# A change to a kernel

A Trainium2 kernel in raw Bass. Each change is traced through the code before it is run; then its result is given, and at the end why.

## The inputs

From the reference program:

~~~python
D_MODEL = 1024
BATCH = 1
SEQ = 512
DEPTH = 2
DEC_BATCH = 8
DEC_SEQ = 1
PAST_LEN = 256
PAGE_SIZE = 128
N_EVEN = (DEPTH + 1) // 2
N_ODD = DEPTH // 2
D_MIX = D_MODEL
H_A = 4
DV_A = D_MIX // 2 // H_A
DK_A = DV_A // 2
GLA_RANK = 16
GLA_TAU = 16.0
H_B = 4
DK_B = D_MIX // 2 // H_B
DV_B = DK_B
CONV_W = 4
H_C = 8
HD_C = D_MIX // 2 // H_C
D_RNN = D_MIX // 2
H_D = 8
BD_D = D_RNN // H_D
RG_C = 8.0
D_FF = ((8 * D_MODEL // 3 + 255) // 256) * 256
CHUNK = 64
Q_BLOCK = 128
EPS = 1e-6
EVEN_SIZES = (H_A * DK_A, H_A * DK_A, H_A * DV_A, H_A * DV_A, GLA_RANK, 3 * H_B * DK_B, H_B * DV_B, H_B, H_B)
ODD_SIZES = (H_C * HD_C, H_C * HD_C, H_C * HD_C, D_RNN, D_RNN)
D_IN_EVEN = sum(EVEN_SIZES)
D_IN_ODD = sum(ODD_SIZES)
kernel_name = 'hybrid_gla_gdn_stickbreak_rglru_macaron_step'
~~~

The reference program's inputs, by name, type and shape:

~~~text
x_prompt: float32 [1, 512, 1024]
x_sample: float32 [8, 1, 1024]
state_gla: float32 [1, 8, 4, 64, 128]
state_gdn: float32 [1, 8, 4, 128, 128]
state_gdn_conv: float32 [1, 8, 3, 1536]
cache_sb_k: float32 [1, 20, 128, 8, 64]
cache_sb_v: float32 [1, 20, 128, 8, 64]
state_rg_h: float32 [1, 8, 512]
state_rg_conv: float32 [1, 8, 3, 512]
page_table: int32 [8, 2]
ln_ffn: float32 [2, 2, 1024]
ffn_w_gate: float32 [2, 2, 1024, 2816]
ffn_w_up: float32 [2, 2, 1024, 2816]
ffn_w_down: float32 [2, 2, 2816, 1024]
ln_mix_e: float32 [1, 1024]
w_in_e: float32 [1, 1024, 3608]
gla_w_gate: float32 [1, 16, 256]
gla_b_gate: float32 [1, 256]
gla_onorm: float32 [1, 128]
gdn_conv_w: float32 [1, 4, 1536]
gdn_a_log: float32 [1, 4]
gdn_dt_bias: float32 [1, 4]
gdn_onorm: float32 [1, 128]
w_out_e: float32 [1, 1024, 1024]
ln_mix_o: float32 [1, 1024]
w_in_o: float32 [1, 1024, 2560]
sb_bias: float32 [1, 8]
rg_conv_w: float32 [1, 4, 512]
rg_conv_b: float32 [1, 512]
rg_w_a: float32 [1, 8, 64, 64]
rg_b_a: float32 [1, 512]
rg_w_x: float32 [1, 8, 64, 64]
rg_b_x: float32 [1, 512]
rg_lambda: float32 [1, 512]
w_out_o: float32 [1, 1024, 1024]
ln_final: float32 [1024]
~~~

## The kernel

This version passes the check below. Parts that the changes do not touch are left out, as marked.

~~~python
from contextlib import ExitStack
import concourse.bass as bass
from concourse import mybir
F32 = mybir.dt.float32
F32R = mybir.dt.float32r
I32 = mybir.dt.int32
ACT = mybir.ActivationFunctionType
ALU = mybir.AluOpType
AX = mybir.AxisListType
P = 128
EPS = 1e-6
# ... lines 12 to 17 stand in the diff
UNIT = 8
LN_EXP = "natural_log_exp_and_others"
STAGES = [("ffn", 0), ("mix_e", 0), ("ffn", 1), ("ffn", 2), ("mix_o", 0), ("ffn", 3)]
def loop(engine, first, last, body):
    if last - first == 1:
        body(first)
    elif last > first:
        with engine.Fori(first, last) as t:
            body(t)
def build_step(nc, i, o):
    TP = i["x_prompt"].shape[1]
    TS = i["x_sample"].shape[0]
    TOK = TP + TS
# ... lines 31 to 34 left out
    NB = TP // P
    LAYERS = i["ln_ffn"].shape[0]
    HB = i["gdn_a_log"].shape[1]
    HA = i["state_gla"].shape[2]
# ... lines 39 to 41 left out
    HC = i["sb_bias"].shape[1]
    HDC = i["cache_sb_k"].shape[4]
    PAGES = i["page_table"].shape[1]
    POOL = i["cache_sb_k"].shape[1]
    CW = i["gdn_conv_w"].shape[1]
    KR = i["state_rg_h"].shape[2] // P
    HP = HA // 2
    QKV = 3 * HB
# ... lines 50 to 52 left out
    O_TILES = 5 * KR
# ... lines 54 to 80 left out
    KC = HC // 2
    WC = HC * HDC
    O_PARTS = HA + HB if ("mix_e", 0) in STAGES else 0
    assert NB == 4 and TP == 512 and HDC * 2 == P and KC == KR and TS == HC
    SCORE = [(0, TP), (TP, TP - P), (2 * TP, TP - 2 * P), (2 * TP - P, P)]
    SCORES = 2 * TP + 2 * P
# ... lines 87 to 91 left out
    with ctx:
        def sb(name, shape, dt=F32, stack=ctx):
            return stack.enter_context(nc.sbuf_tensor(name, shape, dt))
        def sem(name):
            return ctx.enter_context(nc.semaphore(name))
        ident = sb("ident", [P, P])
        ones = sb("ones", [P, P])
# ... lines 99 to 115 left out
        def banks(n, m):
            return PS[:, n:n + m, :].rearrange("p a b -> p (a b)")
# ... lines 118 to 124 left out
        st = ExitStack()
# ... lines 126 to 128 left out
        st = ExitStack()
# ... lines 130 to 138 left out
        st = ExitStack()
# ... lines 140 to 142 left out
        BQ, BK, BV = 0, HB, 2 * HB
        AQ, AK, AV, AR, BZ = QKV, QKV + HP, QKV + 2 * HP, QKV + 2 * HP + HA, QKV + 2 * HP + 2 * HA
        st = ExitStack()
        oE = sb("oE", [P, E_TILES, TOK], F32R, st)
        st.close()
        st = ExitStack()
# ... lines 149 to 185 left out
        def cut(l):
            if l < 2 * HP:
                return prE[:, AQ + l, 0:TP].rearrange("p (h t) -> p h t", h=HB)
            return dq[:, l - 2 * HP].rearrange("p h t -> p (h t)").rearrange("p (h t) -> p h t", h=HB)
        def tile_pair(n):
            return 3 if n >= GLA_AT + 2 else 2 + n % 2 if n >= QKV else n % 4
        OX, OY, OQ, OK, OV = 0, KR, 2 * KR, 2 * KR + KC, 2 * KR + 2 * KC
        st = ExitStack()
        oO = sb("oO", [P, O_TILES, TOK], F32R, st)
        st.close()
        st = ExitStack()
        prO = sb("prO", [P, O_TILES, TOK], F32, st)
        tailO = sb("tailO", [P, KR, TAIL], F32, st)
# ... lines 199 to 205 stand in the diff
        rawO = sb("rawO", [P, 2, CW - 1 + TOK], F32, rg_at)
        rgR = sb("rgR", [P, KR, TOK], F32, rg_at)
        rgI = sb("rgI", [P, KR, TOK], F32, rg_at)
        rgA = sb("rgA", [P, KR, TOK], F32, rg_at)
        rgT = sb("rgT", [P, KR, TOK], F32, rg_at)
        rg_at.close()
        vtok = sb("vtok", [P, NB, WC], F32, st)
        ktok = sb("ktok", [P, NB, WC], F32, st)
# ... lines 214 to 220 stand in the diff
        own = sb("own", [TS * HC, HC], F32, st)
        of_sample = sb("of_sample", [TS * HC, TS], F32, st)
        st.close()
        shared.close()
# ... lines 225 to 232 stand in the diff
        dif = sb("dif", [P, HB, P], F32, st)
        EG = sb("EG", [P, HB, P], F32, st)
        QKr = sb("QKr", [P, HB, P], F32, st)
# ... lines 236 to 256 left out
        x_loaded = [sem(f"x_loaded{n}") for n in range(XG)]
        p_loaded, s_loaded = sem("p_loaded"), sem("s_loaded")
        consts = sem("consts")
        setup_t, prm_ready = sem("setup_t"), sem("prm_ready")
        w_loaded = [sem(f"w_loaded{n}") for n in range(STAGE_SLOTS)]
        hi_ready, lo_ready, unit_done = sem("hi_ready"), sem("lo_ready"), sem("unit_done")
        x_ready, sq_ready, ssum_zero, ssum_added = sem("x_ready"), sem("sq_ready"), sem("ssum_zero"), sem("ssum_added")
        norm_sum, ln_ready, rstd_ready = sem("norm_sum"), sem("ln_ready"), sem("rstd_ready")
        h_hi, h_lo = sem("h_hi"), sem("h_lo")
        gate_read, gate_ready, up_read, prod_ready, act_hi, act_lo = (
            sem(n) for n in "gate_read gate_ready up_read prod_ready act_hi act_lo".split())
        y_row, stored = sem("y_row"), sem("stored")
        y_t, SETUP_T = setup_t, 4 + KD
        y_ready, PRM_READY = prm_ready, 6
        e_free, e_loaded, e_consts = sem("e_free"), sem("e_loaded"), sem("e_consts")
        small_part = sem("small_part")
        pe_read, conv_step, silu_e = sem("pr_read_e"), sem("conv_step_e"), sem("silu_e")
        dve_chain, act_chain = sem("dve_chain"), sem("act_chain")
        gla_z, gla_sp, gla_r, gdn_sp, gates = (sem(n) for n in ("gla_z", "gla_sp", "gla_r", "gdn_sp", "gates"))
        hn_sq, hn_sum, hn_rn, hn_done = sem("hn_sq"), sem("hn_sum"), sem("hn_rn"), sem("hn_done")
        tail_row, tail_stored, e_stored = sem("tail_row"), sem("tail_stored"), sem("e_stored")
        col_t, col_ready = sem("col_t"), sem("col_ready")
        (ga_exp, ga_dif, ga_fac, ga_fac2, ga_att, ga_attc, ga_mask, ga_vt, ga_vtc, ga_kdt, ga_kdtc, ga_o, ga_oc,
         ga_s, ga_sc) = (sem("ga_" + n) for n in
            "exp dif fac fac2 att attc mask vt vtc kdt kdtc o oc s sc".split())
        (gb_bc, gb_eg, gb_dif, gb_rel, gb_kq, gb_qkr, gb_dt0, gb_lm, gb_dm, gb_kv, gb_ks, gb_vb, gb_d0, gb_d0c, gb_t1, gb_t1c,
         gb_dd, gb_ddc, gb_wt, gb_vn, gb_vnc, gb_o, gb_oc, gb_s, gb_sc, gb_qg, gb_c1) = (
            sem("gb_" + n) for n in ("bc eg dif rel kq qkr dt0 lm dm kv ks vb d0 d0c t1 t1c dd ddc wt vn vnc o oc "
                                     "s sc qg c1").split())
        (sa_bc, sa_eg, sa_zero, sa_diag, sa_ks, sa_ksc, sa_kst, sa_qk, sa_vn, sa_r, sa_rc, sa_b, sa_kv, sa_st, sa_o) = (
            sem("sa_" + n) for n in "bc eg zero diag ks ksc kst qk vn r rc b kv st o".split())
        o_hi, o_lo = sem("o_hi"), sem("o_lo")
        o_loaded, o_stored = sem("o_loaded"), sem("o_stored")
        o_consts, CONSTS = consts, 3
        po_read, conv_step_o, xo_ready = sem("pr_read_o"), sem("conv_step_o"), sem("xo_ready")
        rg_c1, rg_c2, rg_z, rg_sig, rg_u, rg_a, rg_m, rg_mult, rg_gelu, rg_od = (
            sem("rg_" + n) for n in "c1 c2 z sig u a m mult gelu od".split())
# ... lines 294 to 301 stand in the diff
        sm_sum = sem("sm_sum")
        block = ctx.enter_context(nc.Block())
        def loads(b, per, t, q):
            return 16 * ((b + q) // STAGE_SLOTS + 1 + per // STAGE_SLOTS * t)
        @block.sync
        def _(sp):
            def unit_free(u):
                sp.wait_ge(hi_ready, u - STAGE_SLOTS + 1)
                sp.wait_ge(lo_ready, u - STAGE_SLOTS + 1)
            def load(s, src, tiles=UNIT):
                slot = s % STAGE_SLOTS
                dst = stage[:, slot, 0:tiles * P].rearrange("p (k n) -> p k n", n=P)
                sp.dma_start(dst, src).then_inc(w_loaded[slot], 16)
            def tiled(w):
                return w.rearrange("(k p) n -> p k n", p=P)
            def small_rows():
                for dst, group, first in ((prow_a, ROWS_A, NF), (prow_b, ROWS_B, NA)):
                    for name, n in group:
                        r = PRM[name] - first
                        sp.dma_start(dst[r:r + n, :], rows(i[name])).then_inc(p_loaded, 16)
                sp.dma_start(hrow_g[:], i["state_gdn_conv"][0].rearrange("b w n -> (b w) n")).then_inc(s_loaded, 16)
                sp.dma_start(hrow_r[:], i["state_rg_conv"][0].rearrange("b w n -> (b w) n")).then_inc(s_loaded, 16)
                sp.dma_start(hrow_0[:], i["state_rg_h"][0]).then_inc(s_loaded, 16)
# ... lines 325 to 353 left out
            def mix_e():
# ... lines 355 to 362 left out
                sp.dma_start(dst[:, :, 0:RANK], w[:, :, la:la + RANK]).then_inc(small_part, 16)
                sp.dma_start(dst[:, :, 32:32 + HB], w[:, :, ab:ab + HB]).then_inc(small_part, 16)
                sp.wait_ge(small_part, 32)
                sp.dma_start(dst[:, :, 64:64 + HB], w[:, :, ab + HB:ab + 2 * HB]).then_inc(w_loaded[slot], 16)
# ... lines 367 to 382 left out
        def _(pool):
# ... lines 384 to 388 left out
            pool.memset(ones[:], 1.0).then_inc(consts, 1)
            pool.memset(ident[:], 1.0).then_inc(consts, 1)
            pool.wait_ge(consts, 2)
            pool.affine_select(out=ident[:], in_=ident[:], compare_op=ALU.is_equal, fill=0.0, base=0,
                               pattern=[[-1, P]], channel_multiplier=1).then_inc(consts, 1)
            pool.wait_ge(ssum_zero, 1)
            for m in range(KD):
# ... lines 396 to 398 left out
                pool.tensor_tensor(ssum[:], ssum[:], tmp[:, m % 4, :], ALU.add).then_inc(ssum_added, 1)
            def mix_e():
                def select(m, op, base, pattern, mult):
                    pool.wait_ge(e_consts, select.n)
                    pool.affine_select(out=m, in_=m, compare_op=op, fill=0.0, base=base, pattern=pattern,
                                       channel_multiplier=mult).then_inc(e_consts, 1)
# ... lines 405 to 429 left out
                for c in range(NB):
                    pool.wait_ge(ga_attc, c + 1)
                    a = attT[:].rearrange("p a b t -> p (a b) t")
                    pool.affine_select(out=a, in_=a, compare_op=ALU.is_ge, fill=0.0, base=0,
                                       pattern=[[0, HA], [1, P]], channel_multiplier=-1).then_inc(ga_mask, 1)
# ... lines 435 to 453 left out
                for c in range(NB):
                    pool.wait_ge(gb_dt0, c + 1)
                    for l in range(LEVELS):
                        m = masks[:, l + 1:l + 2, :].to_broadcast([P, HB, P])
                        pool.tensor_tensor(cut(l), Lt[:], m, ALU.mult).then_inc(gb_lm, 1)
# ... lines 459 to 463 left out
                         stA_s[par * DKA:(par + 1) * DKA, :, :, :].rearrange("p b h v -> p (b h) v"))
                save(o["gdn_s"][0].rearrange("b h k v -> k (b h) v"), stB_s[:].rearrange("p b h v -> p (b h) v"))
            def mix_o():
# ... lines 467 to 476 stand in the diff
                        half = slice(q * (P // 2), (q + 1) * (P // 2))
# ... lines 478 to 484 stand in the diff
                    for p in range(PAGES):
                        at = g % TS * PAGES + p
                        page = nc.values_load(ptab[0:1, at:at + 1], engines=[mybir.EngineType.Pool], min_val=0,
                                              max_val=POOL - 1,
                                              skip_runtime_bounds_check_because="the table names pages of the pool")
                        pool.dma_start(pages[:, g % 4, p, :],
                                       cache[0, bass.ds(page, 1)].rearrange("a t h d -> t (a h d)"))\
                            .then_inc(page_loaded[g % 4], 16)
                def save(dst, src):
                    pool.dma_start(dst, src).then_inc(o_stored, 16)
                pool.wait_ge(rg_od, KR)
# ... lines 496 to 509 stand in the diff
                for g in range(4):
                    load_pages(g)
                save(o["rgc_s"][0, :, 0:CW - 2, :], i["state_rg_conv"][0, :, 1:CW - 1, :])
# ... lines 513 to 517 left out
                save(o["sbk_s"][0, :, 0].rearrange("b h d -> b (h d)"), rowS[:, 1, :])
                save(o["sbv_s"][0, :, 0].rearrange("b h d -> b (h d)"), rowS[:, 2, :])
                pool.wait_ge(k_rows, NB + 2)
                save(o["rgh_p"][0], rowX[0:1, 0, :])
                save(o["rgh_s"][0], rowX[1:1 + TS, 0, :])
                save(o["rgc_p"][0, 0], rowX[0:CW - 1, 1, :])
                save(o["rgc_s"][0, :, CW - 2, :], rowX[CW - 1:TAIL, 1, :])
# ... lines 525 to 535 stand in the diff
            for name, f in STAGES:
                if name == "mix_e":
                    mix_e()
                elif name == "mix_o":
                    mix_o()
            for a in range(2):
                pool.wait_ge(y_row, KD // 2 * (a + 1))
                part = slice(a * DM // 2, (a + 1) * DM // 2)
# ... lines 544 to 553 left out
        def _(act):
            def split(b, per, t, q):
                s = b + q
                act.wait_ge(w_loaded[s % STAGE_SLOTS], loads(b, per, t, q))
                if not isinstance(t, int) or s + per * t >= SPLIT_SLOTS:
                    act.wait_ge(unit_done, s + per * t - SPLIT_SLOTS + 1)
                act.activation(whi[:, s % SPLIT_SLOTS, :], stage[:, s % STAGE_SLOTS, :], ACT.Copy)\
                   .then_inc(hi_ready, 1)
# ... lines 562 to 572 left out
            def norm(k):
# ... lines 574 to 578 left out
                act.activation(rstd[:], rstd[:], ACT.Exp, scale=-0.5).then_inc(rstd_ready, 1)
# ... lines 580 to 613 left out
            def link(ins):
                chain[0] += 1
                ins.then_inc(act_chain, 1)
                act.wait_ge(act_chain, chain[0])
# ... lines 618 to 721 left out
            def gdn(c):
# ... lines 723 to 730 left out
                for h in range(HB):
                    kt = banks(4, 1)[:, h * P:(h + 1) * P]
                    last = act.activation(kdB[:, h, :], kt, ACT.Copy, scale=colS[:, 3, h:h + 1])
# ... lines 734 to 763 left out
            def update_products(j):
                act.wait_ge(sa_b, j + 1)
                for e in range(2):
# ... lines 767 to 771 left out
                    act.activation(kvS[:, n % 4, :], banks(7 if j % 2 else 3, 1)[:, e * P:(e + 1) * P], ACT.Copy,
                                   scale=prE[:, k, b:b + 1]).then_inc(sa_kv, 1)
# ... lines 774 to 789 left out
            def project_o():
                b = FIRST["mix_o0"]
                for n in range(O_TILES):
                    split_ahead(b, 4, 0, n)
                    if 1 <= n <= KR:
                        act.wait_ge(conv_step_o, 8 * n)
                        act.activation(prO[:, OX + n - 1, :], tmp[:, (n - 1) % 2, :], ACT.Identity,
                                       bias=col("rg_conv_b", n - 1)).then_inc(xo_ready, 1)
# ... lines 798 to 804 left out
            def rg_gates(m):
                act.wait_ge(rg_z, m + 1)
                act.activation(two(rgR[:, m, :]), pair(2), ACT.Sigmoid, bias=col("rg_b_a", m)).then_inc(rg_sig, 1)
                act.activation(two(rgI[:, m, :]), pair(3), ACT.Sigmoid, bias=col("rg_b_x", m)).then_inc(rg_sig, 1)
# ... lines 809 to 812 left out
                act.wait_ge(rg_c2, 2)
                act.activation(rgT[:, m, :], rgR[:, m, :], ACT.Tanh, scale=cc[:, 1, m:m + 1]).then_inc(rg_a, 1)
                act.activation(rgA[:, m, :], rgR[:, m, :], ACT.Exp, scale=cc[:, 0, m:m + 1]).then_inc(rg_a, 1)
            def rg_mult_root(m):
                act.preload_act_table_set(LN_EXP)
                act.wait_ge(rg_m, m + 1)
                link(act.activation(rgR[:, m, :], rgR[:, m, :], ACT.Ln, bias=1e-37))
                act.activation(rgR[:, m, :], rgR[:, m, :], ACT.Exp, scale=0.5).then_inc(rg_mult, 1)
            def rows_o():
                act.wait_ge(rg_od, KR)
                for n in range(NB):
                    act.wait_ge(kv_t, NB + n + 1)
                    act.activation(ktok[:, n, :], banks(4 + n, 1), ACT.Copy).then_inc(k_rows, 1)
                for n, rows in enumerate((1 + TS, TAIL)):
# ... lines 827 to 854 stand in the diff
                        act.wait_ge(sk_o, n + 1)
                        act.activation(prO[r, OQ + n // 2, 0:TP], banks(6, 1)[r, :], ACT.Copy).then_inc(sk_oc, 1)
            def samples_o():
                def flat(n):
                    return smS[:, n].rearrange("p a b h -> p (a b h)")
# ... lines 860 to 866 stand in the diff
                    for b in range(TS):
                        last = act.activation(blocks[:, b * step:b * step + HC], smS[:, 2, p, b, :], ACT.Exp)
                last.then_inc(sm_w, 1)
                act.wait_ge(sm_sum, 2)
                act.activation(prO[:, OQ:OQ + KC, TP:TOK], banks(5, 1)[:, 0:KC * TS].rearrange("p (m b) -> p m b", m=KC),
                               ACT.Copy).then_inc(sm_oc, 1)
                act.wait_ge(sm_oc, 1)
                act.wait_ge(sk_oc, HC)
                act.wait_ge(rg_od, KR)
                for m in range(KC + KR):
                    act.activation(oO[:, OK + m if m < KC else OX + m - KC, :],
                                   prO[:, OQ + m if m < KC else OY + m - KC, :], ACT.Copy).then_inc(o_hi, 1)
# ... lines 879 to 887 left out
            for m in range(KD):
                act.wait_ge(x_ready, m + 1)
                act.activation(hh[:, m, :], xT[:, m, :], ACT.Copy, scale=col("ln_ffn", m)).then_inc(h_hi, 1)
# ... lines 891 to 922 left out
        def _(dve):
            def split(b, per, t, q):
                s = b + q
                slot = s % SPLIT_SLOTS
                dve.wait_ge(hi_ready, s + per * t + 1)
                if not isinstance(t, int) or s + per * t >= SPLIT_SLOTS:
                    dve.wait_ge(unit_done, s + per * t - SPLIT_SLOTS + 1)
                dve.tensor_tensor(wlo[:, slot, :], stage[:, s % STAGE_SLOTS, :], whi[:, slot, :].bitcast(F32),
                                  ALU.subtract).then_inc(lo_ready, 1)
# ... lines 932 to 938 left out
            def add_square(k, m, slot):
# ... lines 940 to 948 left out
                dve.tensor_tensor(ssum[:], ssum[:], tmp[:, slot, :], ALU.add).then_inc(ssum_added, 1)
# ... lines 950 to 1009 left out
            def link(ins):
                chain[0] += 1
                ins.then_inc(dve_chain, 1)
                dve.wait_ge(dve_chain, chain[0])
# ... lines 1014 to 1115 left out
            def gla_even(c):
# ... lines 1117 to 1124 left out
                for h in range(HP):
# ... lines 1126 to 1131 left out
                    last = dve.tensor_scalar(kdA[:, h, :], gG[:, h, t], end, None, ALU.subtract)
                last.then_inc(ga_dif, 1)
            def gla_odd(c):
                if c:
                    dve.wait_ge(ga_s, c)
                    for h in range(HP):
                        last = dve.scalar_tensor_tensor(out=stA[:, h, :], in0=stA[:, h, :], scalar=eA[:, h, P - 1:P],
# ... lines 1139 to 1174 left out
            def gdn(c):
# ... lines 1176 to 1184 left out
                for h in range(HB):
                    last = dve.tensor_scalar(vbB[:, h, :], bank(5)[:, h, :], beta[:, h:h + 1], None, ALU.mult)
                link(last)
                dve.wait_ge(gb_wt, c + 1)
                for h in range(HB):
                    last = dve.scalar_tensor_tensor(out=vbB[:, h, :], in0=bank(7)[:, h, :], scalar=colS[:, 1, h:h + 1],
# ... lines 1191 to 1209 left out
                for h in range(HB):
                    last = dve.scalar_tensor_tensor(out=stB[:, h, :], in0=stB[:, h, :], scalar=EG[:, h, P - 1:P],
                                                    in1=bank(5)[:, h, :], op0=ALU.mult, op1=ALU.add)
                last.then_inc(gb_sc, 1)
            def samples_e():
                s = slice(TP, TOK)
                R = HB * TS
# ... lines 1217 to 1229 left out
                for par in range(2):
                    r = slice(par * DKA, (par + 1) * DKA)
                    last = dve.tensor_copy(heads(diag[r, par * R2:par * R2 + (R2 - 1) * (W2 + 1) + 1:W2 + 1], HP), eaS[r])
# ... lines 1233 to 1249 left out
                for par in range(2):
                    va = prE[:, AV + par:AV + HA:2, s]
                    link(dve.tensor_tensor(va, heads(banks(4 + par, 1)[:, 0:R2], HP), va, ALU.mult))
                    last = dve.tensor_tensor(va, heads(turned[:, 2 * R + par * R2:2 * R + (par + 1) * R2], HP), va, ALU.add)
                last.then_inc(sa_o, 1)
            def update_states(j):
                for e in range(2):
# ... lines 1257 to 1263 left out
                    dve.scalar_tensor_tensor(out=state, in0=state, scalar=decay, in1=kvS[:, n % 4, :],
                                             op0=ALU.mult, op1=ALU.add).then_inc(sa_st, 1)
            def out_norm_e():
                for n in range(HA + HB + 1):
# ... lines 1268 to 1274 left out
                    if n:
                        m = n - 1
                        dve.wait_ge(o_hi, m + 1)
                        at = AV + m if m < HA else BV + m - HA
                        dve.tensor_tensor(oE[:, at, :], prE[:, at, :], oE[:, AR + m, :].bitcast(F32), ALU.subtract)\
                           .then_inc(o_lo, 1)
            def project_o(s):
                b = FIRST["mix_o0"]
                for n in range(O_TILES):
# ... lines 1284 to 1293 left out
                    if n >= KR:
                        take(two(prO[:, n, :]), pair(n % 4 if n < 2 * KR else n % 2),
                             HDC ** -0.5 if OQ <= n < OK else 1.0).then_inc(po_read, 1)
# ... lines 1297 to 1303 left out
                    if n == KR + 1:
                        dve.wait_ge(o_loaded, 96)
                        dve.tensor_scalar(sbb[:, 1, :], sbb[:, 0, :], -1.0, None, ALU.mult).then_inc(rg_c2, 1)
# ... lines 1307 to 1311 left out
                        dve.tensor_scalar(cc[:, 1, :], cc[:, 3, :], RG_C, None, ALU.mult).then_inc(rg_c2, 1)
# ... lines 1313 to 1322 left out
            def rg_mult_square(m):
                dve.wait_ge(rg_a, 3 * m + 3)
                link(dve.tensor_tensor(rgR[:, m, :], rgA[:, m, :], rgA[:, m, :], ALU.mult))
                dve.scalar_tensor_tensor(out=rgR[:, m, :], in0=rgR[:, m, :], scalar=1.0, in1=rgT[:, m, :],
                                         op0=ALU.add, op1=ALU.mult).then_inc(rg_m, 1)
                y = prO[:, OY + m, :]
                dve.scalar_tensor_tensor(out=y, in0=tmp[:, 2 + m % 2, :], scalar=1.0, in1=y,
                                         op0=ALU.add, op1=ALU.mult).then_inc(rg_gelu, 1)
                link(dve.tensor_tensor(rgI[:, m, :], rgI[:, m, :], prO[:, OX + m, :], ALU.mult))
            def rg_scan(m):
# ... lines 1333 to 1336 left out
                link(dve.tensor_copy(b[:, 0:1], rgI[:, m, 0:1]))
                dve.tensor_tensor_scan(x[:, 0:TP], a[:, 0:TP], b[:, 0:TP], 0.0, ALU.mult, ALU.add)
                link(dve.tensor_tensor(x[:, TP:TOK], a[:, TP:TOK], h0T[:, m, :], ALU.mult))
                link(dve.tensor_tensor(x[:, TP:TOK], x[:, TP:TOK], b[:, TP:TOK], ALU.add))
                y = prO[:, OY + m, :]
                dve.scalar_tensor_tensor(out=y, in0=x, scalar=0.5, in1=y, op0=ALU.mult, op1=ALU.mult)\
                   .then_inc(rg_od, 1)
            def rows_o():
                for n in range(NB):
                    dve.wait_ge(kv_t, n + 1)
                    dve.tensor_copy(vtok[:, n, :], banks(n, 1)).then_inc(v_rows, 1)
                for n in range(3):
# ... lines 1349 to 1395 stand in the diff
                dve.wait_ge(sm_ln, 1)
                link(dve.tensor_scalar(z, z, 0.0, None, ALU.max))
                dve.tensor_tensor(w, w, sp, ALU.subtract)
                dve.tensor_tensor(z, z, sp, ALU.add).then_inc(sm_step, 1)
                dve.wait_ge(sm_sum, 1)
                acc = banks(3, 1)[:, 0:PAGES * TS * HC]
# ... lines 1402 to 1408 stand in the diff
                                  own[:].rearrange("p (h a) -> p h a", a=1).to_broadcast([rows, HC, HDC]), ALU.mult)\
                   .then_inc(sm_step, 1)
                for m in range(KC + KR):
                    dve.wait_ge(o_hi, O_PARTS + m + 1)
                    at, high = (OQ + m, OK + m) if m < KC else (OY + m - KC, OX + m - KC)
                    dve.tensor_tensor(oO[:, at, :], prO[:, at, :], oO[:, high, :].bitcast(F32), ALU.subtract)\
                       .then_inc(o_lo, 1)
            def turned_in(m):
                dve.wait_ge(setup_t, 3 + m)
                dve.tensor_copy(xT[:, m, 0:TP], banks(TURNED[m % 4], 1)).then_inc(x_ready, 1)
            def low_in(m):
                dve.wait_ge(h_hi, m + 1)
                dve.scalar_tensor_tensor(out=hl[:, m, :], in0=xT[:, m, :], scalar=col("ln_ffn", m),
                                         in1=hh[:, m, :].bitcast(F32), op0=ALU.mult, op1=ALU.subtract).then_inc(h_lo, 1)
# ... lines 1423 to 1470 left out
        def _(pe):
# ... lines 1472 to 1575 left out
            def mm1(out, w, x):
                return pe.matmul(out, w, x, start=True, stop=True)
# ... lines 1578 to 1644 left out
            def row_of(r, width=P):
                def of(rows):
                    return ident[0:rows, r:r + 1].to_broadcast([rows, width])
                return of
# ... lines 1649 to 1721 left out
            def samples_e():
# ... lines 1723 to 1725 left out
                R = HB * TS
# ... lines 1727 to 1771 left out
            def project_o(s):
                b = FIRST["mix_o0"]
                for n in range(O_TILES):
                    early = n < 2 * KR
                    if n >= 2 * KR and (n - 2 * KR) % 3 == 0:
                        m = (n - 2 * KR) // 3
                        pe.wait_ge(o_loaded, 96)
# ... lines 1779 to 1797 left out
            def rows_o():
# ... lines 1799 to 1805 left out
                for n, tiles in enumerate((OQ, OK, OV)):
                    pe.wait_ge(v_rows, n + 1)
                    for m in range(KC):
                        mm = turn(banks(n, 1)[0:TS, m * P:(m + 1) * P], prO[:, tiles + m, TP:TOK], P)
# ... lines 1810 to 1812 left out
                for m in range(KR):
                    mm = turn(banks(3, 1)[0:1 + TS, m * P:(m + 1) * P], prO[:, OX + m, TP - 1:TOK], P)
                mm.then_inc(row_t, 1)
                pe.wait_ge(k_rows, 1)
                for m in range(KR):
                    mm = turn(banks(4, 1)[0:TAIL, m * P:(m + 1) * P], tailO[:, m, :], P)
                mm.then_inc(row_t, 1)
# ... lines 1820 to 1863 stand in the diff
                    acc = banks(3, 1)[:, p * n:(p + 1) * n]
                    mm = pe.matmul(acc, after[:], x[p], start=True, stop=p == PAGES - 1)
                    for later in range(p + 1, PAGES):
# ... lines 1867 to 1873 stand in the diff
                        mm = pe.matmul(banks(4, 1)[0:n, :], smW[:, p, b].rearrange("p b h -> p (b h)"),
                                       pages[:, b % 4, p, :], start=b + p == 0, stop=b == TS - 1 and p == PAGES - 1)
                    mm.then_inc(sm_pv, 1)
                pe.wait_ge(sm_step, 4)
                for m in range(KC):
                    mm = mm1(banks(5, 1)[:, m * TS:(m + 1) * TS], smO[:, m * P:(m + 1) * P], of_sample[:])
                mm.then_inc(sm_sum, 1)
            def turn(dst, src, n):
                return pe.transpose(dst, src, ident[0:n, 0:n])
# ... lines 1883 to 1911 left out
            for m in range(KR):
                turn(banks(4, 1)[:, (QKV + m) * n:(QKV + m + 1) * n], hrow_r[:, m * P:(m + 1) * P], n)
                at = (QKV + KR) * n + m * TS
# ... lines 1915 to 1962 left out
def kernel(**inputs):
# ... lines 1964 to 1969 left out
    for name, value in inputs.items():
        a = _np.ascontiguousarray(value)
        arrays[f"in_{name}"] = a
        ins[name] = nc.dram_tensor(f"in_{name}", a.shape, _mybir.dt.from_np(a.dtype), kind="ExternalInput").ap()
# ... lines 1974 to 1979 left out
~~~

## The check

Each version is built for the chip and then run in the instruction-level simulator with its race detector on. The run must end, and the outputs must be finite and agree with the reference within bounds. A version can fail by a data race, a semaphore race, a deadlock, NaN or inf, wrong values, a read of memory that it has not written, or a refusal by the build. The simulator fills memory that was never written with NaN and refuses most reads of bytes that still belong to an earlier tile.

## Change 1, to the kernel above

~~~diff
--- before.py
+++ after.py
@@ -12,6 +12,7 @@
 GLA_TAU = 16.0
 RG_C = 8.0
 CLAMP = 80.0
+FAR = 2.0 ** 60
 LOOKAHEAD = 3
 SPLIT_SLOTS = 4
 STAGE_SLOTS = 2
@@ -199,7 +200,8 @@
         wrg = sb("wrg", [P, 2, KR, P], F32, st)
         cc = sb("cc", [P, 4, KR], F32, st)
         after = sb("after", [P, P], F32, st)
-        before = sb("before", [P, P], F32, st)
+        upto = sb("upto", [P, P], F32, st)
+        hide = sb("hide", [P, P], F32, st)
         sbb = sb("sbb", [P, 2, HC], F32, st)
         ptab = sb("ptab", [1, TS * PAGES], I32, st)
         rg_at = ExitStack()
@@ -214,7 +216,7 @@
         rowS = sb("rowS", [TS, 3, WC], F32, st)
         rowX = sb("rowX", [TAIL, 2, KR * P], F32, st)
         pages = sb("pages", [P, 4, PAGES, WC], F32, st)
-        kq = sb("kq", [P, WC], F32, st)
+        kq = sb("kq", [P, PAGES, WC], F32, st)
         smS = sb("smS", [P, 3, PAGES, TS, HC], F32, st)
         smW = sb("smW", [P, PAGES, TS, TS, HC], F32, st)
         smO = sb("smO", [TS * HC, WC], F32, st)
@@ -225,8 +227,7 @@
         st = ExitStack()
         skL = sb("skL", [P, SCORES], F32, st)
         skX = sb("skX", [P, 2, SCORES], F32, st)
-        skY = sb("skY", [P, 3, SCORES], F32, st)
-        skR = sb("skR", [P, TP - P + TP - 2 * P], F32, st)
+        skZ = sb("skZ", [P, 3, SCORES], F32, st)
         st.close()
         st = ExitStack()
         sample_at = st
@@ -294,8 +295,8 @@
         kv_t, row_t = sem("kv_t"), sem("row_t")
         v_rows = sem("v_rows")
         k_rows = sem("k_rows")
-        sk_z, sk_read, sk_ln, sk_added, sk_sp, sk_acc, sk_add, sk_w, sk_mask, sk_o, sk_oc = (
-            sem("sk_" + n) for n in "z read ln added sp acc add w mask o oc".split())
+        sk_z, sk_read, sk_cut, sk_ln, sk_sp, sk_acc, sk_sub, sk_w, sk_o, sk_oc = (
+            sem("sk_" + n) for n in "z read cut ln sp acc sub w o oc".split())
         page_loaded = [sem(f"page_loaded{n}") for n in range(4)]
         sm_q, sm_kq, sm_ln, sm_w, sm_pv, sm_oc = (sem("sm_" + n) for n in "q kq ln w pv oc".split())
         sm_step = sem("sm_step")
@@ -467,10 +468,11 @@
                 pool.wait_ge(unit_done, FIRST["mix_o0"])
                 pool.memset(wrg[:], 0.0).then_inc(o_consts, 1)
                 pool.memset(after[:], 1.0).then_inc(o_consts, 1)
-                pool.memset(before[:], 1.0).then_inc(o_consts, 1)
+                pool.memset(upto[:], 1.0).then_inc(o_consts, 1)
+                pool.memset(hide[:], 0.0).then_inc(o_consts, 1)
                 pool.dma_start(sbb[:, 0, :], i["sb_bias"][0:1, :].to_broadcast([P, HC])).then_inc(o_loaded, 16)
                 pool.dma_start(ptab[:], i["page_table"].rearrange("(x b) p -> x (b p)", x=1)).then_inc(o_loaded, 16)
-                pool.wait_ge(o_consts, CONSTS + 3)
+                pool.wait_ge(o_consts, CONSTS + 4)
                 for n, w in enumerate(("rg_w_a", "rg_w_x")):
                     for q in range(2):
                         src = i[w][0].rearrange("(m q) a b -> q a m b", q=2)[q]
@@ -478,7 +480,9 @@
                         pool.dma_start(wrg[half, n, :, half], src).then_inc(o_loaded, 16)
                 pool.affine_select(out=after[:], in_=after[:], compare_op=ALU.is_gt, fill=0.0, base=0,
                                    pattern=[[-1, P]], channel_multiplier=1).then_inc(o_consts, 1)
-                pool.affine_select(out=before[:], in_=before[:], compare_op=ALU.is_gt, fill=0.0, base=0,
+                pool.affine_select(out=upto[:], in_=upto[:], compare_op=ALU.is_ge, fill=0.0, base=0,
+                                   pattern=[[-1, P]], channel_multiplier=1).then_inc(o_consts, 1)
+                pool.affine_select(out=hide[:], in_=hide[:], compare_op=ALU.is_gt, fill=-FAR, base=0,
                                    pattern=[[1, P]], channel_multiplier=-1).then_inc(o_consts, 1)
                 def load_pages(g):
                     cache = i["cache_sb_v" if g >= TS else "cache_sb_k"]
@@ -496,14 +500,14 @@
                 pool.memset(smW[:], 0.0).then_inc(o_consts, 1)
                 pool.memset(own[:], 0.0).then_inc(o_consts, 1)
                 pool.memset(of_sample[:], 1.0).then_inc(o_consts, 1)
-                pool.wait_ge(o_consts, CONSTS + 8)
+                pool.wait_ge(o_consts, CONSTS + 10)
                 for b in range(TS):
                     pool.affine_select(out=own[:], in_=own[:], compare_op=ALU.not_equal, fill=1.0, base=-HC * b,
                                        pattern=[[-1, HC]], channel_multiplier=1).then_inc(o_consts, 1)
-                    pool.wait_ge(o_consts, CONSTS + 9 + b)
+                    pool.wait_ge(o_consts, CONSTS + 11 + b)
                 pool.affine_select(out=of_sample[:], in_=of_sample[:], compare_op=ALU.is_ge, fill=0.0, base=0,
                                    pattern=[[-HC, TS]], channel_multiplier=1).then_inc(o_consts, 1)
-                pool.wait_ge(o_consts, CONSTS + 9 + TS)
+                pool.wait_ge(o_consts, CONSTS + 11 + TS)
                 pool.affine_select(out=of_sample[:], in_=of_sample[:], compare_op=ALU.is_ge, fill=0.0, base=HC - 1,
                                    pattern=[[HC, TS]], channel_multiplier=-1).then_inc(o_consts, 1)
                 pool.wait_ge(o_loaded, 96)
@@ -525,11 +529,6 @@
                 for n in range(HC):
                     pool.wait_ge(sm_kq, n + 1)
                     load_pages(n + 4)
-                    pool.wait_ge(sk_w, n + 1)
-                    for at, _ in SCORE:
-                        block_w = skY[:, n % 3, at:at + P]
-                        last = pool.tensor_tensor(block_w, block_w, before[:], ALU.mult)
-                    last.then_inc(sk_mask, 1)
                 for g in range(TS + 4, 2 * TS):
                     pool.wait_ge(sm_pv, g - 3 - TS)
                     load_pages(g)
@@ -827,28 +826,26 @@
                     act.wait_ge(row_t, 4 + n)
                     act.activation(rowX[0:rows, n, :], banks(3 + n, 1)[0:rows, :], ACT.Copy).then_inc(k_rows, 1)
             def stick():
-                z = banks(0, 3)[:, 0:SCORES]
+                def scores(h):
+                    act.wait_ge(sk_z, h + 1)
+                    if h >= 3:
+                        act.wait_ge(sk_o, h - 2)
+                    act.activation(skZ[:, h % 3, :], banks(0, 3)[:, 0:SCORES], ACT.Identity, bias=sbb[:, 0, h:h + 1])\
+                       .then_inc(sk_read, 1)
                 act.preload_act_table_set(LN_EXP)
-                act.wait_ge(rg_c2, 2)
+                act.wait_ge(o_loaded, 96)
+                scores(0)
                 for h in range(HC + 2):
                     if h < HC:
-                        act.wait_ge(sk_z, h + 1)
-                        if h >= 2:
-                            act.wait_ge(sk_acc, h - 1)
-                        act.activation(skX[:, h % 2, :], z, ACT.Relu, bias=sbb[:, 0, h:h + 1])
-                        if h >= 3:
-                            act.wait_ge(sk_o, h - 2)
-                        act.activation(skY[:, h % 3, :], z, ACT.Relu, scale=-1.0, bias=sbb[:, 1, h:h + 1])
-                        if h:
-                            act.wait_ge(sk_added, h)
-                        act.activation(skL[:], z, ACT.Abs, bias=sbb[:, 0, h:h + 1]).then_inc(sk_read, 1)
-                        act.wait_ge(sk_read, h + 1)
-                        link(act.activation(skL[:], skL[:], ACT.Exp, scale=-1.0))
+                        act.wait_ge(sk_cut, h + 1)
+                        link(act.activation(skL[:], skL[:], ACT.Exp))
                         act.activation(skL[:], skL[:], ACT.Ln, bias=1.0).then_inc(sk_ln, 1)
+                    if h + 1 < HC:
+                        scores(h + 1)
                     if 1 <= h <= HC:
-                        act.wait_ge(sk_add, h)
-                        a = (h - 1) % 3
-                        act.activation(skY[:, a, :], skY[:, a, :], ACT.Exp, scale=-1.0).then_inc(sk_w, 1)
+                        n = h - 1
+                        act.wait_ge(sk_sub, n + 1)
+                        act.activation(skZ[:, n % 3, :], skZ[:, n % 3, :], ACT.Exp).then_inc(sk_w, 1)
                     if h >= 2:
                         n = h - 2
                         r = slice(n % 2 * HDC, (n % 2 + 1) * HDC)
@@ -860,7 +857,7 @@
                 act.wait_ge(sm_step, 1)
                 softplus_abs(flat(1), flat(0), 0.0).then_inc(sm_ln, 1)
                 act.wait_ge(sm_step, 3)
-                act.wait_ge(o_consts, CONSTS + 10 + TS)
+                act.wait_ge(o_consts, CONSTS + 12 + TS)
                 for p in range(PAGES):
                     blocks = smW[:, p].rearrange("p a b h -> p (a b h)")
                     step = (TS + 1) * HC
@@ -1349,47 +1346,38 @@
                     dve.wait_ge(row_t, n + 1)
                     dve.tensor_copy(rowS[:, n, :], banks(n, 1)[0:TS, :]).then_inc(v_rows, 1)
             def stick():
-                def mask(buf, a):
-                    for at, _ in SCORE:
-                        last = dve.tensor_tensor(buf[:, a, at:at + P], buf[:, a, at:at + P], before[:], ALU.mult)
-                    return last
-                dve.wait_ge(o_consts, CONSTS + 5)
-                def add_later(n):
-                    dve.wait_ge(sk_acc, n + 1)
-                    dve.tensor_tensor(skY[:, n % 3, :], skY[:, n % 3, :], banks(3, 3)[:, 0:SCORES], ALU.add)\
-                       .then_inc(sk_add, 1)
+                def cut(h):
+                    dve.wait_ge(sk_read, h + 1)
+                    if h:
+                        dve.wait_ge(sk_sp, h)
+                    dve.tensor_scalar(skL[:], skZ[:, h % 3, :], CLAMP, None, ALU.min).then_inc(sk_cut, 1)
+                cut(0)
                 for h in range(HC):
-                    a = h % 2
-                    if h:
-                        add_later(h - 1)
                     dve.wait_ge(sk_ln, h + 1)
-                    link(dve.tensor_tensor(skX[:, a, :], skX[:, a, :], skL[:], ALU.add))
-                    link(mask(skX, a))
-                    x1, x2, x3 = (skX[:, a, at:at + w] for at, w in SCORE[1:])
-                    w1 = TP - P
-                    dve.tensor_copy(skR[:, w1:w1 + P], x2[:, 0:P])
-                    dve.tensor_copy(skR[:, 0:P], x1[:, 0:P])
-                    link(dve.tensor_tensor(skR[:, w1 + P:], x2[:, P:], x3, ALU.add))
-                    dve.tensor_tensor(skR[:, P:w1], x1[:, P:], skR[:, w1:], ALU.add).then_inc(sk_sp, 1)
-                    dve.tensor_tensor(skY[:, h % 3, :], skY[:, h % 3, :], skL[:], ALU.add).then_inc(sk_added, 1)
-                    dve.wait_ge(sk_added, h + 1)
+                    if h >= 2:
+                        dve.wait_ge(sk_acc, h - 1)
+                    dve.tensor_tensor(skX[:, h % 2, :], skZ[:, h % 3, :], skL[:], ALU.max).then_inc(sk_sp, 1)
+                    if h + 1 < HC:
+                        cut(h + 1)
                     sample_scores(h)
-                add_later(HC - 1)
+                    dve.wait_ge(sk_acc, h + 1)
+                    dve.tensor_tensor(skZ[:, h % 3, :], skZ[:, h % 3, :], banks(3, 3)[:, 0:SCORES], ALU.subtract)\
+                       .then_inc(sk_sub, 1)
             def sample_scores(b):
                 dve.wait_ge(sm_q, b + 1)
                 dve.wait_ge(page_loaded[b % 4], 16 * PAGES * (b // 4 + 1))
-                for p in range(PAGES):
-                    link(dve.tensor_tensor(kq[:], pages[:, b % 4, p, :], banks(7, 1), ALU.mult))
-                    last = dve.tensor_reduce(smS[:, 0, p, b, :], kq[:].rearrange("p (h d) -> p h d", h=HC), AX.X, ALU.add)
-                    if p < PAGES - 1:
-                        link(last)
-                last.then_inc(sm_kq, 1)
-                dve.wait_ge(sm_kq, b + 1)
+                if b:
+                    dve.wait_ge(sm_kq, b)
+                q = banks(7, 1).rearrange("p (a n) -> p a n", a=1).to_broadcast([P, PAGES, WC])
+                link(dve.tensor_tensor(kq[:], pages[:, b % 4], q, ALU.mult))
+                dve.tensor_reduce(smS[:, 0, :, b, :], kq[:].rearrange("p a (h d) -> p a h d", h=HC), AX.X, ALU.add)\
+                   .then_inc(sm_kq, 1)
             def samples_o():
                 z, sp, w = (smS[:, n] for n in range(3))
                 def flat(x):
                     return x.rearrange("p a b h -> p (a b) h")
                 bias = sbb[:, 0:1, :].to_broadcast([P, PAGES * TS, HC])
+                dve.wait_ge(sm_kq, TS)
                 dve.tensor_tensor(flat(z), flat(z), bias, ALU.add).then_inc(sm_step, 1)
                 dve.wait_ge(sm_step, 1)
                 dve.tensor_scalar(w, z, 0.0, None, ALU.min)
@@ -1402,7 +1390,7 @@
                 dve.tensor_tensor(w.rearrange("p a b h -> p (a b h)"), w.rearrange("p a b h -> p (a b h)"), acc,
                                   ALU.subtract).then_inc(sm_step, 1)
                 dve.wait_ge(sm_pv, TS)
-                dve.wait_ge(o_consts, CONSTS + 10 + TS)
+                dve.wait_ge(o_consts, CONSTS + 12 + TS)
                 rows = TS * HC
                 dve.tensor_tensor(smO[:].rearrange("p (h d) -> p h d", h=HC),
                                   banks(4, 1)[0:rows, :].rearrange("p (h d) -> p h d", h=HC),
@@ -1820,44 +1808,54 @@
             def stick():
                 pe.wait_ge(v_rows, NB + 3)
                 pe.wait_ge(k_rows, NB + 2)
-                for h in range(HC + 2):
+                pe.wait_ge(o_consts, CONSTS + 7)
+                def score(h):
+                    r = slice(h % 2 * HDC, (h % 2 + 1) * HDC)
+                    if h:
+                        pe.wait_ge(sk_read, h)
+                    for n, (at, w) in enumerate(SCORE):
+                        z = banks(0, 3)[:, at:at + w]
+                        pe.matmul(z, prO[r, OK + h // 2, n * P:(n + 1) * P], prO[r, OQ + h // 2, n * P:TP],
+                                  start=True, stop=False)
+                        mm = pe.matmul(z[:, 0:P], ident[:], hide[:], start=False, stop=True)
+                    mm.then_inc(sk_z, 1)
+                def q_row(b):
+                    if b:
+                        pe.wait_ge(sm_kq, b)
+                    mm1(banks(7, 1), row_of(b)(TS), rowS[:, 0, :]).then_inc(sm_q, 1)
+                score(0)
+                q_row(0)
+                score(1)
+                for h in range(HC + 1):
+                    if h + 2 < HC:
+                        score(h + 2)
                     if h < HC:
-                        r = slice(h % 2 * HDC, (h % 2 + 1) * HDC)
                         if h:
-                            pe.wait_ge(sk_read, h)
-                        for n, (at, w) in enumerate(SCORE):
-                            mm = mm1(banks(0, 3)[:, at:at + w], prO[r, OK + h // 2, n * P:(n + 1) * P],
-                                     prO[r, OQ + h // 2, n * P:TP])
-                        mm.then_inc(sk_z, 1)
-                    if 1 <= h <= HC:
-                        a = (h - 1) % 2
-                        if h > 1:
-                            pe.wait_ge(sk_add, h - 1)
-                        pe.wait_ge(sk_sp, h)
-                        later = [skR[:, 0:TP - P], skR[:, TP - P:], skX[:, a, SCORE[3][0]:SCORE[3][0] + P]]
+                            pe.wait_ge(sk_sub, h)
+                        pe.wait_ge(sk_sp, h + 1)
                         for n, (at, w) in enumerate(SCORE):
                             acc = banks(3, 3)[:, at:at + w]
-                            mm = pe.matmul(acc, after[:], skX[:, a, at:at + w], start=True, stop=n == NB - 1)
-                            if n < NB - 1:
-                                mm = pe.matmul(acc[:, P:], ones[:], later[n], start=False, stop=True)
+                            mm = pe.matmul(acc, upto[:], skX[:, h % 2, at:at + w], start=True, stop=n == NB - 1)
+                            for c in range(n + 1, NB):
+                                at_c, w_c = SCORE[c]
+                                mm = pe.matmul(acc[:, w - w_c:], ones[:], skX[:, h % 2, at_c:at_c + w_c], start=False,
+                                               stop=c == NB - 1)
                         mm.then_inc(sk_acc, 1)
-                    if h < HC:
-                        if h:
-                            pe.wait_ge(sm_kq, h)
-                        mm1(banks(7, 1), row_of(h)(TS), rowS[:, 0, :]).then_inc(sm_q, 1)
-                    if h >= 2:
-                        n = h - 2
+                    if h >= 1:
+                        n = h - 1
                         r = slice(n % 2 * HDC, (n % 2 + 1) * HDC)
                         if n:
                             pe.wait_ge(sk_oc, n)
-                        pe.wait_ge(sk_mask, n + 1)
+                        pe.wait_ge(sk_w, n + 1)
                         for c, (at, w) in enumerate(SCORE):
                             mm = pe.matmul(banks(6, 1)[r, c * P:TP], vtok[:, c, n * HDC:(n + 1) * HDC],
-                                           skY[:, n % 3, at:at + w], start=c == 0, stop=c == NB - 1)
+                                           skZ[:, n % 3, at:at + w], start=c == 0, stop=c == NB - 1)
                         mm.then_inc(sk_o, 1)
+                    if h + 1 < HC:
+                        q_row(h + 1)
             def samples_o():
                 pe.wait_ge(sm_step, 2)
-                pe.wait_ge(sk_add, HC)
+                pe.wait_ge(sk_sub, HC)
                 n = TS * HC
                 x = [smS[:, 0, p].rearrange("p b h -> p (b h)") for p in range(PAGES)]
                 for p in range(PAGES):
@@ -1867,7 +1865,7 @@
                         mm = pe.matmul(acc, ones[:], x[later], start=False, stop=later == PAGES - 1)
                 mm.then_inc(sm_sum, 1)
                 pe.wait_ge(sm_w, 1)
-                pe.wait_ge(o_consts, CONSTS + 10 + TS)
+                pe.wait_ge(o_consts, CONSTS + 12 + TS)
                 for b in range(TS):
                     pe.wait_ge(page_loaded[b % 4], 16 * PAGES * ((b + TS) // 4 + 1))
                     for p in range(PAGES):
~~~

### Trace

1. Hunks in order.
 - Constant `FAR = 2.0 ** 60`.
 - `before` becomes `upto`, and `hide` is added (512 B).
 - `kq` grows to `[P, PAGES, WC]`.
 - `skY` becomes `skZ` and `skR` goes.
 - The `sk_*` semaphore list changes: `cut` and `sub` come; `added`, `add` and `mask` go.
 - Pool: one more memset and one more select, shifted `o_consts` counts, mask multiply removed.
 - ACT `stick`: a `scores` helper, Exp/Ln on `skL`, in-place Exp on `skZ`.
 - DVE `stick`: `cut`, max, subtract; `sample_scores` works on all pages at once; `samples_o` gets a `sm_kq` wait.
 - PE `stick`: scores two heads ahead, mask added by matmul, inclusive sums.
 - PE `samples_o`: new waits.

2. Is every `o_consts` number right? `CONSTS` is 3. The memsets of wrg, after, upto and hide give +1 to +4, and Pool waits `CONSTS + 4`. The three selects give +5, +6, +7. smW, own and of_sample give +8 to +10, and Pool waits `CONSTS + 10`. The own select at b=0 gives +11 against `CONSTS + 11 + b`; at b=7 it gives +18. The first of_sample select gives +19 = 11+TS, the second +20 = 12+TS. The consumers wait `CONSTS + 12 + TS`. PE waits `CONSTS + 7` before reading upto and hide, which covers both. All increments come from one engine, so no other increment can stand in.

3. Do the masks mean the right thing? The key is the partition and the query is the column. `hide` keeps 0 where f - p > 0, else -2^60. `matmul(z[:, 0:P], ident[:], hide[:])` gives ident.T @ hide = hide, added to the diagonal block. The old `before` kept 1 under the same test. `upto` is 1 for k >= m; as stationary operand it sums keys k >= m, own key included.

4. Is the arithmetic equivalent and finite? A masked element is about -2^60: the min leaves it, Exp gives 0, Ln(0+1)=0, max(-2^60, 0)=0, so it adds nothing. The final exp(-2^60 - acc) is 0. For an ordinary z, skX = softplus(z); above 80 the Exp is held at about 5.5e34. The old weight was exp(-(softplus(-z) + later)); the new one is exp(z - softplus(z) - later), the same quantity. No inf arises, and 0 times 2^60 inside the matmul is 0.

5. PSUM written bits. SCORE is (0,512), (512,384), (1024,256), (896,128). Pieces 1 and 3 share the second bank. The Trainium skill (PSUM page) states that a starting matmul clears the bits of the whole bank, not the data. Piece 3 starts after piece 1's last accumulating matmul, in `score` and in the sums alike, and matmuls land in issue order. Piece 1 in the sums: upto over 384 columns, then c=2 at `acc[:, 128:]` width 256, c=3 at `acc[:, 256:]` width 128. Query alignment is (c-n)*128 = w - w_c. For n=0 the offsets are 128, 256, 384. No output crosses a bank.

6. Could the 64-row score matmul and the 128-row mask matmul collide in one bank? The collision warning is for different row tiles of one tiling mode; here one operand set is the full array and MATMULs complete in program order. The fp32 operands ident and hide are both in SBUF and match in dtype.

7. First trips. PE: score(0), q_row(0), score(1) waiting `sk_read` 1, from ACT `scores(0)`. DVE `cut(0)` gives `sk_cut` 1; ACT Exp, a link, Ln give `sk_ln` 1; `scores(1)` needs `sk_z` 2, present, and gives `sk_read` 2. PE score(2) passes on 2. DVE max gives `sk_sp` 1; `cut(1)` passes on `sk_read` 2 and `sk_sp` 1. PE sums give `sk_acc` 1; q_row(1) needs `sm_kq` 1, which DVE gives before its `sk_acc` wait. DVE then gives `sk_sub` 1.

8. Middle trip h=3. PE score(5) needs `sk_read` 5: ACT trip 3, `sk_cut` 4 from DVE `cut(3)` in trip 2, then `scores(4)` needing `sk_z` 5 and `sk_o` 2, both from PE trip 2. PE sums need `sk_sub` 3 and `sk_sp` 4. The `sk_acc` 3 behind `sk_sub` 3 came in PE trip 2, and `sk_sp` 4 needs `sk_ln` 4 and the earlier `sk_acc` 2. PE output n=2 needs `sk_oc` 2 (end of ACT trip 3) and `sk_w` 3 (same trip, on `sk_sub` 3). ACT's copy n=1 waits `sk_o` 2, already there. No cycle.

9. Last trips. Score stops at head 7 (h=5). PE h=7 sums head 7 and outputs head 6; DVE gives `sk_sub` 8; ACT h=8 gives `sk_w` 8 and copies head 6; PE h=8 has `sk_oc` 7 and gives `sk_o` 8; ACT h=9 copies head 7. `sk_oc` reaches 8 = HC.

10. Buffer reuse.
 - skZ slot for head k: the last reader is PE output k-3, and `sk_o` k-2 is awaited.
 - skX: `sk_acc` h-1 covers head h-2.
 - skL: `cut(h)` waits `sk_sp` h, so the max of head h-1 has finished; ACT's Exp to Ln has a link.
 - The in-place subtract follows `sk_acc`, which follows `sk_sp` and so the max that read skZ.
 - Banks 0-2: `sk_read` h. Banks 3-5: `sk_sub` h. Bank 6: `sk_oc`. Bank 7: `sm_kq`.
 - The initial banks 0-7 are freed by `v_rows` NB+3 and `k_rows` NB+2.

11. In `stick` ACT no longer waits `rg_c2`, which guarded `sbb[:, 1]`. It now reads only `sbb[:, 0]`, filled by DMA. Six DMAs give 96, and `act.wait_ge(o_loaded, 96)` is the full count. Removing the Pool multiply takes its `sk_w` waits away, but PE now waits `sk_w` directly.

12. `sample_scores`: is kq overwritten while the last reduce reads it? `if b: dve.wait_ge(sm_kq, b)` closes that. The product is linked before the reduce. One operand is in PSUM with a zero-step broadcast, the other in SBUF; the shapes are [128,2,512]. The reduce goes from [128,2,8,64] to `smS[:, 0, :, b, :]`, [128,2,8]. Pool reloads slot n%4 on `sm_kq` n+1, after the product. `samples_o` now waits `sm_kq` 8 before reading smS.

13. Placement. The sk buffers shrink by 2560 B at the end, with the survivors unmoved. The mix_o stack grows by 512 + 2048 = 2560 B. vtok through pages already span 43008 B against 37464 B of the rg group, so kq and everything behind it stay clear of that group. The total cannot be formed, since persistent allocations are left out.

14. PE `samples_o` reuses bank 3 after `sk_sub` 8, when the final subtract has read it. The riskiest new access is ACT writing skZ one head ahead, closed by `act.wait_ge(sk_o, h - 2)`. Next is the shared-bank accumulation, closed by piece order. Nothing printed gives a fault; small doubts remain about space and unseen lines. The forecast is a pass.

Verdict before the run: it passes the check (chance of passing: 88 in 100).

### Result

The version passed the check.

## Why change 1 passed

A near version failed with a data race:

~~~text
RaceCondition: Single-core race (core 0)
READ(smS) without proper synchronization with prior op WRITE(smS) which is DVE instruction #1367, but this READ is only synchronized with DVE instructions through #1366.
Prior Instruction I-6625 : DVE TensorReduce wait:S[dve_chain]>=82 out=[dt.float32@smS_set+56:[[384, 128], [64, 2], [1, 8]]] in=[dt.float32@kq_set:[[1024, 128], [64, 16], [1, 64]]] op=AluOpType.add axis=AxisListType.X  update:S[sm_kq]++1
Current Instruction I-6628 : DVE TensorTensor out=[dt.float32@smS_set:[[384, 128], [1, 128]]] in=[dt.float32@smS_set:[[384, 128], [1, 128]], dt.float32@sbb_set:[[16, 128], [0, 16], [1, 8]]] op=AluOpType.add  update:S[sm_step]++1
~~~

From that version to this one:

~~~diff
--- before.py
+++ after.py
@@ -1378,4 +1378,5 @@
                     return x.rearrange("p a b h -> p (a b) h")
                 bias = sbb[:, 0:1, :].to_broadcast([P, PAGES * TS, HC])
+                dve.wait_ge(sm_kq, TS)
                 dve.tensor_tensor(flat(z), flat(z), bias, ALU.add).then_inc(sm_step, 1)
                 dve.wait_ge(sm_step, 1)
~~~

The easiest place to break was the hand-over of the sample scores inside DVE. Change 1 replaced `dve.wait_ge(sm_kq, b + 1)`, which stood after every sample, with `if b: dve.wait_ge(sm_kq, b)` before the next product. Counting by hand, the call with b = 7 waits only for 7, so the eighth reduce into `smS[:, 0, :, b, :]` is not covered by any wait inside `sample_scores`. Then `samples_o` reads and rewrites all of `flat(z)`. `dve.wait_ge(sm_kq, TS)` waits for 8 and closes this.

The near version lacks only that line. Its message names the pair: I-6625, a TensorReduce writing at `smS_set+56`, which is 7 * 8 and so sample 7, and I-6628, the bias add over 128 values. DVE is known finished only through #1366, one short of the reduce, #1367.

The deciding rule comes from the message: queue order on DVE does not count as completion. The Trainium skill's page "VectorE: DVE Perf Modes" agrees that a same-engine read-after-write needs more than the DRAIN. It also reports that one intervening DVE op removed the stale read. The final `skZ` subtract stands between here, so the chip would likely read correctly even in the near version (not run).

The trace in hindsight. The forecast was right. Step 12 decided it: it found `if b: dve.wait_ge(sm_kq, b)` for `kq`, and the wait for 8 before `smS` is read, which is the line the near version lacks. It did not spell out that the last in-loop wait reaches only 7. Step 14 ranked the `skZ` write one head ahead as riskiest; `act.wait_ge(sk_o, h - 2)` does close that. The recount agrees on `o_consts` to +20, 96 for `o_loaded`, 2560 B each way, and 43008 B against 37464 B. Step 13 left the full space total open because allocations are left out; the pass settles that it builds.

To carry over. When a wait after each trip is moved to before the next trip, count what it reaches on the last trip, and look for a separate wait before the first reader after the loop, even on the same engine.
